# A change to a kernel

A Trainium2 kernel in Tile. Each change is traced through the code before it is run; then its result is given, and at the end why.

## The inputs

From the reference program:

~~~python
D_MODEL = 2048
BATCH = 1
SEQ = 512
DEPTH = 1
CHUNK = 64
Q_BLOCK = 128
D_SSM = D_MODEL // 2
SSD_HEADDIM = 64
SSD_HEADS = D_SSM // SSD_HEADDIM
SSD_GROUPS = 2
SSD_STATE = 128
SSD_CONV = 4
SSD_CONV_DIM = D_SSM + 2 * SSD_GROUPS * SSD_STATE
MLA_V = 128
MLA_HEADS = (D_MODEL - D_SSM) // MLA_V
MLA_NOPE = 128
MLA_ROPE = 64
MLA_Q_RANK = 512
MLA_KV_RANK = 256
ROPE_THETA = 10000.0
D_IN_PROJ = D_SSM + SSD_CONV_DIM + SSD_HEADS + MLA_Q_RANK + MLA_KV_RANK + MLA_ROPE
D_FF = 5632
FFN_CONV = 3
PLE_DIM = 256
NORM_EPS = 1e-6
kernel_name = "hybrid_ssd_mla_convffn_ple_block"
~~~

The reference program's inputs, by name, type and shape:

~~~text
x: float32 [1, 512, 2048]
p: float32 [1, 1, 512, 256]
positions: int32 [1, 512]
mix_norm_w: float32 [1, 2048]
w_in: float32 [1, 2048, 3408]
conv_w: float32 [1, 4, 1536]
conv_b: float32 [1, 1536]
dt_bias: float32 [1, 16]
a_log: float32 [1, 16]
d_skip: float32 [1, 16]
ssd_norm_w: float32 [1, 1024]
q_a_norm_w: float32 [1, 512]
w_q_b: float32 [1, 512, 1536]
kv_a_norm_w: float32 [1, 256]
w_kv_b: float32 [1, 256, 2048]
w_out: float32 [1, 2048, 2048]
ffn_norm_w: float32 [1, 2048]
w_ffn_up: float32 [1, 2048, 11264]
ffn_conv_w: float32 [1, 3, 11264]
ffn_conv_b: float32 [1, 11264]
w_ffn_down: float32 [1, 5632, 2048]
ple_norm_w: float32 [1, 2048]
w_ple_gate: float32 [1, 2048, 2048]
b_ple_gate: float32 [1, 2048]
w_ple_proj: float32 [1, 256, 2048]
ple_post_norm_w: float32 [1, 2048]
final_norm_w: float32 [2048]
~~~

## The kernel

This version passes the check below.

~~~python
import math
from contextlib import ExitStack
import concourse.bass as bass
import concourse.tile as tile
from concourse import mybir
from concourse._compat import with_exitstack
F32 = mybir.dt.float32
F32R = mybir.dt.float32r
I32 = mybir.dt.int32
AF = mybir.ActivationFunctionType
ALU = mybir.AluOpType
AX = mybir.AxisListType
P = 128
S = 512
NT = S // P
DM = 2048
KT = DM // P
D_SSM = 1024
NH = 16
HD = 64
CH = 64
NST = 128
QR = 512
KVR = 256
MH = 8
NOPE = 128
ROPE = 64
VD = 128
DFF = 5632
PLE = 256
EPS = 1e-6
SCALE = 1.0 / math.sqrt(NOPE + ROPE)
BIG = 3.0e38
PI = 3.1415925
RND = 12582912.0
INV710 = 0.0014084508238220826
D710 = 6.0288706728107443e-05
INV2PI = 0.15915494309189535
C2A = 6.28125
C2B = 0.0019350051879882812
C2C = 3.019915981956753e-07
_LAYOUT = [
    ("ident", 128), ("mixg", 16), ("ones", 128), ("mhalf", 4),
    ("strict", 128), ("tri", 128), ("minmask", 128), ("freq", 1), ("sgn", 1),
    ("ffng", 16), ("pleg", 16), ("qag", 4), ("kvag", 2), ("ssdg", 8),
    ("convw", 48), ("convb", 12), ("dskip", 8), ("dtb", 1), ("alog", 1),
    ("fcw", 264), ("fcb", 88),
]
_OFF = {}
_o = 0
for _n, _w in _LAYOUT:
    _OFF[_n] = (_o, _w)
    _o += _w
NCONST = _o
NEARLY = 128 + 16 + 128 + 4
@with_exitstack
def block_kernel(ctx, tc, ins, out, dbg=None, stop=None):
    nc = tc.nc
    PS = bass.MemoryType.PSUM
    x, p, positions, consts = ins["x"], ins["p"], ins["positions"], ins["consts"]
    w_in, w_q_b, w_kv_b, w_out = ins["w_in"], ins["w_q_b"], ins["w_kv_b"], ins["w_out"]
    w_up, w_down = ins["w_ffn_up"], ins["w_ffn_down"]
    w_gate, w_proj = ins["w_ple_gate"], ins["w_ple_proj"]
    cpool = ctx.enter_context(tc.tile_pool(name="cpool", bufs=1))
    small = ctx.enter_context(tc.tile_pool(name="small", bufs=1))
    wpool = ctx.enter_context(tc.tile_pool(name="wpool", bufs=1))
    spool = ctx.enter_context(tc.tile_pool(name="spool", bufs=64))
    dpool = ctx.enter_context(tc.tile_pool(name="dpool", bufs=1, space=bass.MemoryType.DRAM))
    psum = ctx.enter_context(tc.tile_pool(name="psum", bufs=8, space=PS))
    cnt = [0]
    def nm(s):
        cnt[0] += 1
        return f"{s}_{cnt[0]}"
    def slot(name, dt=F32):
        return spool.tile([P, 512], dt, tag="s", name=nm(name))
    def bank(name):
        return psum.tile([P, 512], F32, tag="ps", name=nm(name))
    def tiny(name, w=4, bufs=6):
        return small.tile([P, w], F32, tag=f"t{w}_{bufs}", name=nm(name), bufs=bufs)
    def D(name, ap):
        if dbg is not None:
            dbg(nc, name, ap)
    cst = cpool.tile([P, NCONST], F32, name="cst")
    nc.scalar.dma_start(cst[:, :NEARLY], consts[:, :NEARLY])
    def C(name, a=0, b=None):
        o, w = _OFF[name]
        return cst[:, o + a:o + (w if b is None else b)]
    ident = C("ident")
    ones = C("ones")
    onesr = cpool.tile([P, P], F32R, name="onesr")
    nc.vector.tensor_copy(onesr, ones)
    def shaped(t, shape):
        if len(shape) == 2:
            return t[:, :shape[0] * shape[1]].rearrange("p (a b) -> p a b", a=shape[0])
        return t[:, :shape[0]]
    def wload(src, shape):
        raw = wpool.tile([P, 1024], F32, tag="raw", name=nm("raw"), bufs=3)
        v = shaped(raw, shape)
        nc.sync.dma_start(v, src)
        return v
    def wparts(shape):
        hi = wpool.tile([P, 1024], F32R, tag="hi", name=nm("whi"), bufs=3)
        lo = wpool.tile([P, 1024], F32R, tag="lo", name=nm("wlo"), bufs=3)
        return shaped(hi, shape), shaped(lo, shape)
    def wsplit(src, shape):
        raw = wload(src, shape)
        hi, lo = wparts(shape)
        nc.scalar.copy(hi, raw)
        nc.vector.tensor_tensor(lo, raw, hi.bitcast(F32), ALU.subtract)
        return hi, lo
    def wunit(w, k0, nk, c0, ncol):
        return wsplit(w[k0 * P:(k0 + nk) * P, c0:c0 + ncol].rearrange("(k p) c -> p k c", p=P),
                      (nk, ncol))
    class Stream:
        def __init__(self, specs):
            self.specs, self.i = specs, 0
            self.nxt = wunit(*specs[0])
        def get(self):
            cur = self.nxt
            self.i += 1
            self.nxt = wunit(*self.specs[self.i]) if self.i < len(self.specs) else None
            return cur
    def acc3(ps, a, b, first, last):
        nc.tensor.matmul(ps, a[0], b[0], start=first, stop=False)
        nc.tensor.matmul(ps, a[0], b[1], start=False, stop=False)
        nc.tensor.matmul(ps, a[1], b[0], start=False, stop=last)
    def cols(w, k, m):
        return w[0][:, k, m * P:(m + 1) * P], w[1][:, k, m * P:(m + 1) * P]
    def split(src, name, new=None):
        hi = (new or slot)(name + "h", F32R)
        lo = (new or slot)(name + "l", F32R)
        nc.scalar.copy(hi, src)
        nc.vector.tensor_tensor(lo, src, hi.bitcast(F32), ALU.subtract)
        return hi, lo
    def split_gain(src, g, name):
        hi = slot(name + "h", F32R)
        lo = slot(name + "l", F32R)
        nc.scalar.activation(hi, src, AF.Copy, scale=g)
        nc.vector.scalar_tensor_tensor(lo, src, g, hi.bitcast(F32), ALU.mult, ALU.subtract)
        return hi, lo
    class SumSq:
        def __init__(self, name):
            self.name, self.n, self.acc = name, 0, None
        def add(self, src):
            sq = slot(self.name + "sq")
            nc.scalar.activation(sq, src, AF.Square)
            if self.n == 0:
                self.acc = sq
            else:
                nc.gpsimd.tensor_tensor(self.acc, self.acc, sq, ALU.add)
            self.n += 1
        def tok(self, dim):
            ps = bank(self.name + "ss")
            for t in range(NT):
                nc.tensor.matmul(ps[:, t:t + 1], self.acc[:, t * P:(t + 1) * P], ones[:, 0:1],
                                 start=True, stop=True)
            ms = tiny("ms")
            nc.vector.tensor_scalar(ms, ps[:, :NT], 1.0 / dim, EPS, ALU.mult, ALU.add)
            self.rt = tiny("rt")
            nc.gpsimd.tensor_tensor(self.rt, ms, C("mhalf"), ALU.pow)
            return self.rt
        def diag(self):
            hi = small.tile([P, NT], F32R, tag="rth", name=nm("rth"), bufs=2)
            lo = tiny("rtl")
            nc.vector.tensor_copy(hi, self.rt)
            nc.vector.tensor_tensor(lo, self.rt, hi.bitcast(F32), ALU.subtract)
            self.dg = []
            for v in (hi.bitcast(F32), lo):
                d = slot("dg", F32R)
                nc.vector.tensor_tensor(d.rearrange("p (t q) -> p t q", t=NT),
                                        ident.unsqueeze(1).to_broadcast([P, NT, P]),
                                        v.unsqueeze(2).to_broadcast([P, NT, P]), ALU.mult)
                self.dg.append(d)
        def bcast(self):
            pb = bank(self.name + "bc")
            for i in range(2):
                nc.tensor.matmul(pb, onesr, self.dg[i], start=i == 0, stop=i == 1)
            rb = slot(self.name + "rb")
            nc.scalar.copy(rb, pb)
            return rb
    def drive(main, filler):
        debt = 0.0
        for wait in main:
            debt += wait
            while debt > 0.0 and filler is not None:
                d = next(filler, None)
                if d is None:
                    filler = None
                else:
                    debt -= d
    xd = dpool.tile([KT, P, S], F32, name="xd")
    ph1 = ctx.enter_context(ExitStack())
    ext = ph1.enter_context(tc.tile_pool(name="ext1", bufs=1))
    def eslot(name, dt=F32):
        return ext.tile([P, 512], dt, tag="e", name=nm(name), bufs=8)
    xg = []
    n0 = SumSq("n0")
    idle = slot("idle", mybir.dt.bfloat16)
    nc.vector.memset(idle, 0.0)
    nc.scalar.activation(slot("idle")[:, :8], idle[:, :8], AF.Copy, scale=0.0)
    pwarm = bank("warm")
    for _ in range(8):
        nc.tensor.matmul(pwarm, idle[:, :P], idle, start=True, stop=True)
    psA = [bank(f"pa{m}") for m in range(7)]
    wA = []
    xr = [None]
    def prep_x(kt):
        if kt == 0:
            xr[0] = shaped(wpool.tile([P, 1024], F32, tag="raw", name=nm("raw"), bufs=3), (NT, 256))
            for i in range(2):
                nc.sync.dma_start(xr[0][:, :, i * P:(i + 1) * P],
                                  x[:, i * P:(i + 1) * P].rearrange("(t p) f -> p t f", p=P))
        elif kt % 2 == 0:
            xr[0] = wload(x[:, kt * P:(kt + 2) * P].rearrange("(t p) f -> p t f", p=P), (NT, 256))
        pt = bank("xt")
        for t in range(NT):
            nc.tensor.transpose(pt[:, t * P:(t + 1) * P], xr[0][:, t, (kt % 2) * P:(kt % 2 + 1) * P], ident)
        xg.append(split_gain(pt, C("mixg", kt, kt + 1), "xg"))
        xt = slot("xt")
        nc.vector.tensor_copy(xt, pt)
        nc.gpsimd.dma_start(xd[kt], xt)
        n0.add(xt)
    def prep_w(kt):
        raw = wload(w_in[kt * P:(kt + 1) * P, 2560:3408], (848,))
        hi, lo = wparts((848,))
        for a, b, o in (((0, 256, 16), (256, 832, 16)) if kt == 0 else ((0, 832, 16),)) + ((832, 848, -832),):
            nc.scalar.copy(hi[:, a:b], raw[:, a + o:b + o])
            nc.vector.tensor_tensor(lo[:, a:b], raw[:, a + o:b + o], hi[:, a:b].bitcast(F32), ALU.subtract)
        wA.append((hi, lo))
    lead = 3
    nx = nw = 0
    for kt in range(KT):
        while nx < min(KT, kt + 1 + min(lead, kt + 1)):
            prep_x(nx)
            nx += 1
        while nw < min(KT, kt + 2):
            prep_w(nw)
            nw += 1
        if kt == 3:
            nc.sync.dma_start(cst[:, NEARLY:], consts[:, NEARLY:])
        if kt == KT - 1:
            n0.tok(DM)
            n0.diag()
        hi, lo = wA[kt]
        for m in range(7):
            if kt == KT - 1 and m == 5:
                rb0 = n0.bcast()
            c0, c1 = m * P, min(848, (m + 1) * P)
            acc3(psA[m][:c1 - c0], (hi[:, c0:c1], lo[:, c0:c1]), xg[kt], kt == 0, kt == KT - 1)
    order = [4, 5, 0, 1, 2, 3] + [-4, -3, -2, -1]
    st = Stream([(w_in, u * 4, 4, 1024 + g * 256, 256) for g in order for u in range(4)])
    nq, nk = SumSq("nq"), SumSq("nk")
    qa, kva = [], []
    for m in range(6):
        t = slot("qa")
        nc.vector.tensor_tensor(t, psA[m], rb0, ALU.mult)
        (qa if m < 4 else kva).append(t)
        (nq if m < 4 else nk).add(t)
    kd = slot("kd")
    nc.vector.tensor_tensor(kd[:80], psA[6][:80], rb0[:80], ALU.mult)
    D("qa", qa[0])
    D("kd", kd[:80])
    def softplus_dt():
        dta = slot("dta")
        nc.gpsimd.memset(dta[:64], 0.0)
        xb = slot("xb")
        nc.vector.tensor_copy(xb[:16], kd[64:80])
        nc.vector.tensor_scalar(xb[:16], xb[:16], C("dtb")[:16], None, ALU.add)
        ax = slot("ax")
        nc.vector.scalar_tensor_tensor(ax[:16], xb[:16], -1.0, xb[:16], ALU.mult, ALU.max)
        ex = slot("ex")
        nc.scalar.activation(ex[:16], ax[:16], AF.Exp, scale=-1.0)
        ea = tiny("ea", 1)
        nc.scalar.activation(ea[:16], C("alog")[:16], AF.Exp)
        den = slot("den")
        nc.vector.tensor_scalar(den[:16], ex[:16], 2.0, None, ALU.add)
        nc.vector.reciprocal(den[:16], den[:16])
        nc.vector.tensor_tensor(ex[:16], ex[:16], den[:16], ALU.mult)
        nc.vector.tensor_tensor(den[:16], ex[:16], ex[:16], ALU.mult)
        pl = ax
        nc.vector.tensor_scalar(pl[:16], den[:16], 1.0 / 17, None, ALU.mult)
        for c in (15, 13, 11, 9, 7, 5, 3):
            nc.vector.scalar_tensor_tensor(pl[:16], pl[:16], 1.0 / c, den[:16], ALU.add, ALU.mult)
        nc.vector.scalar_tensor_tensor(pl[:16], pl[:16], 1.0, ex[:16], ALU.add, ALU.mult)
        nc.vector.tensor_scalar(xb[:16], xb[:16], 0.0, None, ALU.max)
        nc.vector.scalar_tensor_tensor(dta[:16], pl[:16], 2.0, xb[:16], ALU.mult, ALU.add)
        nc.vector.tensor_scalar(dta[32:48], dta[:16], ea[:16], -1.0, ALU.mult, ALU.mult)
        D("dta", dta[:64])
        return dta
    dta = softplus_dt()
    xs = ext.tile([P, 8, S], F32, tag="big", name="xs", bufs=1)
    bc = {}
    zt = [None] * 8
    conv_done = set()
    def conv_x(j, ps):
        u = slot("u")
        nc.vector.tensor_tensor(u, ps, rb0, ALU.mult)
        o = slot("cv")
        cw = C("convw", j * 4, j * 4 + 4)
        nc.scalar.activation(o, u, AF.Identity, scale=cw[:, 3:4], bias=C("convb", j, j + 1))
        for d in (1, 2, 3):
            nc.vector.scalar_tensor_tensor(o[:, d:], u[:, :S - d], cw[:, 3 - d:4 - d], o[:, d:],
                                           ALU.mult, ALU.add)
        if j < 8:
            dst = xs[:, j]
        else:
            dst = slot("bc")
            bc[j - 8] = dst
        nc.scalar.activation(dst, o, AF.Silu)
        conv_done.add(j)
    def in_proj_rest():
        for g in order:
            ps = [bank("pd"), bank("pd")]
            for u in range(4):
                w = st.get()
                for m in range(2):
                    for k in range(4):
                        acc3(ps[m], cols(w, k, m), xg[u * 4 + k], u == 0 and k == 0, u == 3 and k == 3)
                if u == 3:
                    for m in range(2):
                        if g >= 0:
                            conv_x(g * 2 + m, ps[m])
                        else:
                            j = (g + 4) * 2 + m
                            zt[j] = slot("z")
                            nc.vector.tensor_tensor(zt[j], ps[m], rb0, ALU.mult)
                yield 5.2
    def rope_tables():
        posi = slot("posi", I32)
        nc.sync.dma_start(posi, positions[0:1, :].to_broadcast([P, S]))
        ang = slot("ang")
        nc.vector.tensor_copy(ang, posi)
        nc.vector.tensor_scalar(ang, ang, C("freq"), None, ALU.mult)
        q1 = slot("q1")
        nc.vector.tensor_scalar(q1, ang, INV710, RND, ALU.mult, ALU.add)
        nc.vector.tensor_scalar(q1, q1, RND, None, ALU.subtract)
        q1h = slot("q1h", F32R)
        nc.vector.tensor_copy(q1h, q1)
        q1l = slot("q1l")
        nc.vector.tensor_tensor(q1l, q1, q1h.bitcast(F32), ALU.subtract)
        nc.vector.scalar_tensor_tensor(ang, q1h.bitcast(F32), -710.0, ang, ALU.mult, ALU.add)
        nc.vector.scalar_tensor_tensor(ang, q1l, -710.0, ang, ALU.mult, ALU.add)
        nc.vector.tensor_scalar(q1, q1, D710, None, ALU.mult)
        q3 = slot("q3")
        nc.vector.tensor_tensor(q3, ang, q1, ALU.add)
        nc.vector.tensor_scalar(q3, q3, INV2PI, RND, ALU.mult, ALU.add)
        nc.vector.tensor_scalar(q3, q3, RND, None, ALU.subtract)
        for cc in (C2A, C2B, C2C):
            nc.vector.scalar_tensor_tensor(ang, q3, -cc, ang, ALU.mult, ALU.add)
        nc.vector.tensor_tensor(ang, ang, q1, ALU.add)
        nc.vector.tensor_scalar(ang, ang, PI, -PI, ALU.min, ALU.max)
        sint, cost = slot("sint"), slot("cost")
        nc.scalar.activation(sint, ang, AF.Sin)
        nc.scalar.activation(cost, ang, AF.Sin, scale=0.5)
        nc.vector.tensor_tensor(cost, cost, cost, ALU.mult)
        nc.vector.tensor_scalar(cost, cost, -2.0, 1.0, ALU.mult, ALU.add)
        nc.vector.tensor_scalar(sint, sint, C("sgn"), None, ALU.mult)
        return sint, cost
    def rotate(dst, src, rows, co, si):
        tmp = slot("rt")
        for b0 in range(0, rows, 64):
            nc.vector.tensor_tensor(tmp[b0:b0 + 32], src[b0 + 32:b0 + 64], si[b0 + 32:b0 + 64], ALU.mult)
            nc.vector.tensor_tensor(tmp[b0 + 32:b0 + 64], src[b0:b0 + 32], si[b0:b0 + 32], ALU.mult)
        nc.vector.tensor_tensor(dst[:rows], src[:rows], co[:rows], ALU.mult)
        nc.vector.tensor_tensor(dst[:rows], dst[:rows], tmp[:rows], ALU.add)
    A = {}
    def mla_prep():
        yield 15.0
        nq.tok(QR)
        A["rk_t"] = nk.tok(KVR)
        yield 5.0
        nq.diag()
        nk.diag()
        yield 3.0
        A["rq"] = nq.bcast()
        A["rk"] = nk.bcast()
        yield 2.0
        sint, cost = rope_tables()
        yield 15.0
        kr = slot("kr")
        rotate(kr, kd, 64, cost, sint)
        nc.vector.tensor_copy(kr[64:128], kr[:64])
        A["kr"] = kr
        A["krh"], A["krl"] = split(kr, "kr")
        D("kr", kr)
        A["cosq"], A["sinq"] = slot("cosq"), slot("sinq")
        nc.vector.tensor_tensor(A["cosq"], cost, A["rq"], ALU.mult)
        nc.vector.tensor_tensor(A["sinq"], sint, A["rq"], ALU.mult)
        yield 7.0
    def mla_split():
        A["kg"] = [split_gain(kva[j], C("kvag", j, j + 1), "kg") for j in range(2)]
        yield 0.0
        A["qg"] = [split_gain(qa[j], C("qag", j, j + 1), "qg") for j in range(4)]
        yield 3.0
    dense = in_proj_rest()
    drive(mla_prep(), dense)
    while not conv_done.issuperset((8, 9, 10, 11, 0, 1, 2, 3)):
        next(dense)
    D("xs", xs[:, 0])
    D("b0", bc[0])
    dtt = small.tile([P, 4, 64], F32, name="dtt")
    cda = small.tile([P, 8, 16], F32, name="cda")
    dtt = small.tile([P, NT, 64], F32, name="dtt")
    cda = small.tile([P, NT, 16], F32, name="cda")
    adh = small.tile([P, NT, 16], F32R, name="adh")
    adl = small.tile([P, NT, 16], F32, name="adl")
    strictr = cpool.tile([P, P], F32R, name="strictr")
    def ssd_setup():
        yield 5.0
        pdt = bank("pdt")
        for q in range(NT):
            nc.tensor.transpose(pdt[:, q * 64:(q + 1) * 64], dta[:64, q * P:(q + 1) * P], ident[:64, :64])
        nc.vector.tensor_copy(dtt, pdt[:, :256].rearrange("p (q c) -> p q c", q=NT))
        nc.vector.tensor_copy(adh, dtt[:, :, 32:48])
        nc.vector.tensor_tensor(adl, dtt[:, :, 32:48], adh.bitcast(F32), ALU.subtract)
        nc.vector.tensor_copy(strictr, C("strict"))
        yield 3.0
        pcd = bank("pcd")
        for q in range(1, NT - 1):
            nc.tensor.matmul(pcd[:, q * 16:(q + 1) * 16], ones, dtt[:, q, 32:48], start=True, stop=True)
        nc.scalar.activation(cda[:, 1:NT - 1], pcd[:, 16:(NT - 1) * 16].rearrange("p (c h) -> p c h", h=16), AF.Exp)
    def h3(t, h=8):
        return t.rearrange("p (h d) -> p h d", h=h)
    def ssd_group(g):
        G = {}
        cb_, cc_ = bc[g], bc[2 + g]
        hst = [None]
        hs = slice(g * 8, g * 8 + 8)
        def seg_a(q):
            cs = slice(q * P, (q + 1) * P)
            v = G[q] = {}
            if q > 0:
                ab = v["ab"] = eslot("ab")
                nc.gpsimd.tensor_copy(h3(ab), dtt[:, q, 32 + g * 8:40 + g * 8].unsqueeze(2).to_broadcast([P, 8, HD]))
            v["rh"] = []
            for hh in range(2):
                for i, part in enumerate((adh.bitcast(F32), adl)):
                    t = eslot("rh", F32R)
                    h0 = g * 8 + hh * 4
                    eng = nc.vector if i == 0 else nc.gpsimd
                    eng.tensor_tensor(h3(t, 4), part[:, q, h0:h0 + 4].unsqueeze(2).to_broadcast([P, 4, P]),
                                      C("tri").unsqueeze(1).to_broadcast([P, 4, P]), ALU.mult)
                    v["rh"].append(t)
            px = bank("px")
            for j in range(4):
                nc.tensor.transpose(px[:, j * P:(j + 1) * P], xs[:, g * 4 + j, cs], ident)
            pb = bank("pb")
            nc.tensor.transpose(pb[:, :P], cb_[:, cs], ident)
            nc.tensor.matmul(pb[:, P:2 * P], cb_[:, cs], cc_[:, cs], start=True, stop=True)
            xdt = v["xdt"] = slot("xdt")
            nc.vector.tensor_tensor(h3(xdt), h3(px), dtt[:, q, hs].unsqueeze(2).to_broadcast([P, 8, HD]), ALU.mult)
            bt = v["bt"] = small.tile([P, P], F32, tag="bt", name=nm("bt"), bufs=2)
            nc.scalar.copy(bt, pb[:, :P])
            cbm = v["cbm"] = small.tile([P, P], F32, tag="cbm", name=nm("cbm"), bufs=2)
            nc.vector.tensor_tensor(cbm, pb[:, P:2 * P], C("tri"), ALU.mult)
        def seg_b(q):
            v = G[q]
            v["el"] = []
            if q < NT - 1:
                xdd = v["xdd"] = slot("xdd")
            for hh in range(2):
                pg = bank("pg")
                for i in range(2):
                    nc.tensor.matmul(pg, strictr, v["rh"][hh * 2 + i], start=i == 0, stop=i == 1)
                el = slot("el")
                nc.scalar.activation(el, pg, AF.Exp)
                if q < NT - 1:
                    hc = slice(hh * 256, hh * 256 + 256)
                    nc.vector.tensor_tensor(h3(xdd[:, hc], 4), h3(v["xdt"][:, hc], 4),
                                            h3(el, 4)[:, :, P - 1:P].to_broadcast([P, 4, HD]), ALU.mult)
                nc.vector.tensor_tensor(h3(el, 4), h3(el, 4), v["cbm"].unsqueeze(1).to_broadcast([P, 4, P]),
                                        ALU.mult)
                v["el"].append(el)
            if q > 0:
                pe = bank("pe")
                for j in range(4):
                    nc.tensor.matmul(pe[:, j * P:(j + 1) * P], v["ab"][:, j * P:(j + 1) * P], C("tri"),
                                     start=True, stop=True)
                ec = v["ec"] = slot("ec")
                nc.scalar.activation(ec, pe, AF.Exp)
        def seg_c(q):
            v = G[q]
            if q > 0:
                po = v["po"] = bank("po")
                for j in range(4):
                    nc.tensor.matmul(po[:, j * P:(j + 1) * P], hst[0][:, j * P:(j + 1) * P],
                                     cc_[:, q * P:(q + 1) * P], start=True, stop=True)
            if q < NT - 1:
                hn = slot("hst")
                if q > 0:
                    nc.vector.tensor_tensor(h3(hn), h3(hst[0]), cda[:, q, hs].unsqueeze(2).to_broadcast([P, 8, HD]),
                                            ALU.mult)
                pst = bank("pst")
                nc.tensor.matmul(pst, v["bt"], v["xdd"], start=True, stop=True)
                if q > 0:
                    nc.vector.tensor_tensor(hn, pst, hn, ALU.add)
                else:
                    nc.scalar.copy(hn, pst)
                hst[0] = hn
            py = v["py"] = bank("py")
            for h in range(8):
                nc.tensor.matmul(py[(h % 2) * 64:(h % 2) * 64 + 64, (h // 2) * P:(h // 2 + 1) * P],
                                 v["xdt"][:, h * HD:(h + 1) * HD], v["el"][h // 4][:, (h % 4) * P:(h % 4 + 1) * P],
                                 start=True, stop=True)
            xv = xs[:, g * 4:g * 4 + 4, q * P:(q + 1) * P]
            nc.gpsimd.tensor_tensor(xv, xv, C("dskip", g * 4, g * 4 + 4).unsqueeze(2).to_broadcast([P, 4, P]),
                                    ALU.mult)
            if q > 0:
                yt = slot("yt")
                nc.vector.tensor_tensor(yt, v["po"], v["ec"], ALU.mult)
                nc.vector.tensor_tensor(yt, py, yt, ALU.add)
                nc.gpsimd.tensor_tensor(xv, xv, h3(yt, 4), ALU.add)
            else:
                nc.vector.tensor_tensor(xv, h3(py, 4), xv, ALU.add)
            del G[q]
        seg_a(0)
        yield 4.0
        seg_b(0)
        yield 3.0
        for q in range(NT):
            if q < NT - 1:
                seg_a(q + 1)
            yield 4.0
            seg_c(q)
            if q < NT - 1:
                yield 1.5
                seg_b(q + 1)
                yield 3.0
    y_parts = {}
    def gate_norm(g):
        ny = SumSq("ny")
        js = range(g * 4, g * 4 + 4)
        for j in js:
            nc.scalar.activation(zt[j], zt[j], AF.Silu)
        for j in js:
            nc.vector.tensor_tensor(zt[j], zt[j], xs[:, j], ALU.mult)
            ny.add(zt[j])
        yield 2.0
        ny.tok(512)
        ny.diag()
        yield 4.0
        rb = ny.bcast()
        for j in js:
            nc.vector.tensor_tensor(zt[j], zt[j], rb, ALU.mult)
            y_parts[j] = split_gain(zt[j], C("ssdg", j, j + 1), "ys")
        yield 4.0
    drive(ssd_setup(), dense)
    for g in range(2):
        while not conv_done.issuperset(range(g * 4, g * 4 + 4)):
            next(dense)
        drive(ssd_group(g), dense)
    while zt[3] is None:
        next(dense)
    drive(gate_norm(0), dense)
    drive(mla_split(), dense)
    for _ in dense:
        pass
    D("y", xs[:, 0])
    D("y7", xs[:, 7])
    rq, rk, rk_t, kg, kr, krh, krl, cosq, sinq, qg = [
        A[n] for n in ("rq", "rk", "rk_t", "kg", "kr", "krh", "krl", "cosq", "sinq", "qg")]
    ym = [None]
    def mla_weights(hp):
        wq = []
        for u in range(2):
            raw = wload(w_q_b[u * 256:(u + 1) * 256, hp * 384:(hp + 1) * 384]
                        .rearrange("(k p) c -> p k c", p=P), (2, 384))
            hi, lo = wparts((2, 384))
            for a, b, w, o in ((0, 256, 128, 0), (256, 384, 64, 128)):
                for k in range(2):
                    rv = raw[:, k].rearrange("p (h c) -> p h c", h=2)[:, :, o:o + w]
                    hv = hi[:, k, a:b].rearrange("p (h c) -> p h c", h=2)
                    lv = lo[:, k, a:b].rearrange("p (h c) -> p h c", h=2)
                    nc.scalar.copy(hv, rv)
                    nc.vector.tensor_tensor(lv, rv, hv.bitcast(F32), ALU.subtract)
            wq.append((hi, lo))
        return wq
    def mla_pair(hp):
        qn, kn, kf, qf, qst = [], [], [], [], []
        wkv = wunit(w_kv_b, 0, 2, hp * 512, 512)
        for m in range(2):
            ps = bank("pk")
            for kt in range(2):
                acc3(ps, cols(wkv, kt, 2 * m), kg[kt], kt == 0, kt == 1)
            t = slot("kf")
            nc.vector.tensor_tensor(t, ps, rk, ALU.mult)
            kf.append(t)
            kn.append(split(t, "kn"))
        wq = mla_weights(hp)
        for m in range(3):
            ps = bank("pq")
            for kt in range(4):
                acc3(ps, cols(wq[kt // 2], kt % 2, m), qg[kt], kt == 0, kt == 3)
            t = slot("qf")
            if m < 2:
                nc.vector.tensor_tensor(t, ps, rq, ALU.mult)
            else:
                rotate(t, ps, 128, cosq, sinq)
            qf.append(t)
            if m < 2:
                qn.append(split(t, "qn"))
                continue
            for i in range(2):
                r, o = slice(i * 64, i * 64 + 64), slice(64 - i * 64, 128 - i * 64)
                st_ = slot("qs", F32R)
                nc.scalar.copy(st_[r], t[r])
                nc.vector.tensor_tensor(st_[o], t[r], st_[r].bitcast(F32), ALU.subtract)
                qst.append(st_)
        wv = [t.rearrange("p k (h c) -> p k h c", h=2)[:, :, :, P:] for t in wkv]
        vh, vl = eslot("vh", F32R), eslot("vl", F32R)
        v2 = eslot("v2", F32R)
        vf = eslot("vf")
        vp = []
        for t in range(NT):
            ps = bank("pv")[:, :256]
            for kt in range(2):
                acc3(ps, (kg[kt][0][:, t * P:(t + 1) * P], kg[kt][1][:, t * P:(t + 1) * P]),
                     (wv[0][:, kt], wv[1][:, kt]), kt == 0, kt == 1)
            rkt = rk_t[:, t:t + 1]
            if t < 3:
                hi, lo = (vh[:, t * 256:(t + 1) * 256], vl[:, t * 256:(t + 1) * 256]) if t < 2 \
                    else (v2[:, :256], v2[:, 256:])
                nc.scalar.activation(hi, ps, AF.Copy, scale=rkt)
                nc.vector.scalar_tensor_tensor(lo, ps, rkt, hi.bitcast(F32), ALU.mult, ALU.subtract)
                vp.append((hi, lo))
            else:
                nc.scalar.activation(vf[:, :256], ps, AF.Copy, scale=rkt)
                vp.append(vf[:, :256])
        if hp == 0:
            D("qn", qf[0])
            D("qr", qf[2])
            D("kn", kf[0])
            D("v3", vp[3])
        yield 5.0
        prob = {}
        def scores(i):
            rr = slice(i * 64, i * 64 + 64)
            for qb in range(NT):
                qs = slice(qb * P, (qb + 1) * P)
                n = (qb + 1) * P
                ps = bank("psc")
                if qb == 0:
                    nc.tensor.matmul(ps[:, :n], qf[i][:, qs], kf[i][:, :n], start=True, stop=False)
                    nc.tensor.matmul(ps[:, :n], qf[2][rr, qs], kr[rr, :n], start=False, stop=True)
                else:
                    acc3(ps[:, :n], (qn[i][0][:, qs], qn[i][1][:, qs]),
                         (kn[i][0][:, :n], kn[i][1][:, :n]), True, False)
                    nc.tensor.matmul(ps[:, :n], qst[i][:, qs], krh[:, :n], start=False, stop=False)
                    nc.tensor.matmul(ps[:, :n], qst[i][rr, qs], krl[rr, :n], start=False, stop=True)
                nc.vector.tensor_tensor(ps[:, qb * P:n], ps[:, qb * P:n], C("minmask"), ALU.min)
                mx = tiny("mx", 1, 8)
                nc.vector.reduce_max(mx, ps[:, :n], AX.X)
                nc.vector.tensor_scalar(mx, mx, -SCALE, None, ALU.mult)
                pr = slot("pr")
                sm = tiny("sm", 1, 8)
                nc.scalar.activation(pr[:, :n], ps[:, :n], AF.Exp, scale=SCALE, bias=mx, accum_out=sm)
                rs = tiny("rs", 1, 8)
                nc.vector.reciprocal(rs, sm)
                nc.vector.tensor_scalar(pr[:, :n], pr[:, :n], rs, None, ALU.mult)
                prob[i, qb] = pr
        pt_parts = {}
        def transposes(i):
            for kb in range(NT):
                pt = bank("pt")
                for qb in range(kb, NT):
                    nc.tensor.transpose(pt[:, qb * P:(qb + 1) * P], prob[i, qb][:, kb * P:(kb + 1) * P], ident)
                cs = slice(kb * P, S)
                if kb < 3:
                    ph, pl = slot("ph", F32R), slot("pl", F32R)
                    nc.scalar.copy(ph[:, cs], pt[:, cs])
                    nc.vector.tensor_tensor(pl[:, cs], pt[:, cs], ph[:, cs].bitcast(F32), ALU.subtract)
                    pt_parts[i, kb] = (ph, pl)
                else:
                    pf = small.tile([P, P], F32, tag="pf", name=nm("pf"), bufs=2)
                    nc.scalar.copy(pf, pt[:, cs])
                    pt_parts[i, kb] = pf
        def values(i):
            pv = bank("po")
            hc = slice(i * P, (i + 1) * P)
            for kb in range(NT):
                cs = slice(kb * P, S)
                pp = pt_parts[i, kb]
                if kb < 3:
                    acc3(pv[:, cs], (vp[kb][0][:, hc], vp[kb][1][:, hc]), (pp[0][:, cs], pp[1][:, cs]),
                         kb == 0, False)
                else:
                    nc.tensor.matmul(pv[:, cs], vp[kb][:, hc], pp, start=False, stop=True)
            j = hp * 2 + i
            if j == 0:
                ym[0] = ext.tile([P, 8, S], F32R, tag="big", name="ymh", bufs=1)
            hi, lo = ym[0][:, j], slot("ymlo", F32R)
            nc.scalar.copy(hi, pv)
            nc.vector.tensor_tensor(lo, pv, hi.bitcast(F32), ALU.subtract)
            y_parts[8 + j] = (hi, lo)
        scores(0)
        yield 5.0
        scores(1)
        yield 2.0
        transposes(0)
        yield 4.0 if hp else 10.0
        values(0)
        transposes(1)
        yield 6.0
        values(1)
    xT = [None] * KT
    def w_out_gen(half, st, done):
        for cu in range(8):
            ps = [bank("pw"), bank("pw")]
            for u in range(2):
                w = st.get()
                for m in range(2):
                    for k in range(4):
                        acc3(ps[m], cols(w, k, m), y_parts[half * 8 + u * 4 + k], u == 0 and k == 0,
                             u == 1 and k == 3)
                if u == 1:
                    for m in range(2):
                        j = cu * 2 + m
                        if xT[j] is None:
                            xT[j] = slot("xT")
                            nc.sync.dma_start(xT[j], xd[j])
                        nc.vector.tensor_tensor(xT[j], ps[m], xT[j], ALU.add)
                        done(j)
                yield 5.2
    def w_out_specs(half):
        return [(w_out, half * 8 + u * 4, 4, cu * 256, 256) for cu in range(8) for u in range(2)]
    pnd = dpool.tile([NT, 4, P, 512], F32, name="pnd")
    prs = small.tile([P, NT], F32, name="prs")
    def proj_gen():
        praw = wload(p.rearrange("(t p) f -> p t f", p=P), (NT, 256))
        pp = []
        for k in range(2):
            pt = bank("ppt")
            for t in range(NT):
                nc.tensor.transpose(pt[:, t * P:(t + 1) * P], praw[:, t, k * P:(k + 1) * P], ident)
            pp.append(split(pt, "pT"))
        yield 1.7
        pss = small.tile([P, NT, 4], F32, name="pss")
        for nb in range(4):
            w = wunit(w_proj, 0, 2, nb * 512, 512)
            for t in range(NT):
                ts = slice(t * P, (t + 1) * P)
                ps = bank("pp")
                for k in range(2):
                    acc3(ps, (pp[k][0][:, ts], pp[k][1][:, ts]), (w[0][:, k], w[1][:, k]), k == 0, k == 1)
                pr = slot("prj")
                nc.scalar.copy(pr, ps)
                nc.gpsimd.dma_start(pnd[t, nb], pr)
                nc.scalar.activation(pr, ps, AF.Square, accum_out=pss[:, t, nb:nb + 1])
            yield 5.2
        ms = tiny("ms")
        nc.vector.reduce_sum(ms, pss, AX.X)
        nc.vector.tensor_scalar(ms, ms, 1.0 / DM, EPS, ALU.mult, ALU.add)
        nc.gpsimd.tensor_tensor(prs, ms, C("mhalf"), ALU.pow)
    def chain(*gens):
        for g in gens:
            yield from g
    def mla():
        for hp in range(4):
            yield from mla_pair(hp)
    main = mla()
    gn = gate_norm(1)
    next(gn)
    next(main)
    next(gn)
    next(main)
    next(gn)
    fill = chain(w_out_gen(0, Stream(w_out_specs(0)), lambda j: None), proj_gen())
    drive(main, fill)
    for _ in fill:
        pass
    n1 = SumSq("n1")
    xg = [None] * KT
    def renorm(j, gname, nsum):
        xg[j] = split_gain(xT[j], C(gname, j, j + 1), "xg")
        nsum.add(xT[j])
    NCK = DFF // 512
    def up_specs(c):
        return [(w_up, u * 4, 4, part * DFF + c * 512 + h * 256, 256)
                for h in range(2) for part in range(2) for u in range(4)]
    def down_specs(c):
        return [(w_down, c * 4, 4, cu * 256, 256) for cu in range(8)]
    specs = w_out_specs(1) + up_specs(0)
    for c in range(NCK):
        specs += (up_specs(c + 1) if c + 1 < NCK else []) + down_specs(c)
    specs += [(w_gate, u * 2, 2, nb * 512, 512) for nb in range(4) for u in range(8)]
    st = Stream(specs)
    for _ in w_out_gen(1, st, lambda j: renorm(j, "ffng", n1)):
        pass
    D("x1", xT[5])
    ph1.close()
    ph2 = ctx.enter_context(ExitStack())
    ext2 = ph2.enter_context(tc.tile_pool(name="ext2", bufs=1))
    def fslot(name, dt=F32):
        return ext2.tile([P, 512], dt, tag="f", name=nm(name), bufs=16)
    rbf = [None]
    def ffn_conv(t, ps):
        u = fslot("u")
        nc.vector.tensor_tensor(u, ps, rbf[0], ALU.mult)
        o = fslot("o")
        cw = C("fcw", t * 3, t * 3 + 3)
        nc.scalar.activation(o, u, AF.Identity, scale=cw[:, 2:3], bias=C("fcb", t, t + 1))
        for d in (1, 2):
            nc.vector.scalar_tensor_tensor(o[:, d:], u[:, :S - d], cw[:, 2 - d:3 - d], o[:, d:],
                                           ALU.mult, ALU.add)
        return o
    def ffn_up(c):
        gp = []
        for h in range(2):
            pss = []
            for part in range(2):
                ps = [bank("pu"), bank("pu")]
                for u in range(4):
                    w = st.get()
                    for m in range(2):
                        for k in range(4):
                            acc3(ps[m], cols(w, k, m), xg[u * 4 + k], u == 0 and k == 0, u == 3 and k == 3)
                    if c == 0 and h == 0 and part == 1:
                        if u == 0:
                            n1.tok(DM)
                            n1.diag()
                        elif u == 1:
                            rbf[0] = n1.bcast()
                pss.append(ps)
            for m in range(2):
                t = c * 4 + h * 2 + m
                a = ffn_conv(t, pss[0][m])
                b = ffn_conv(44 + t, pss[1][m])
                nc.scalar.activation(a, a, AF.Silu)
                nc.vector.tensor_tensor(a, a, b, ALU.mult)
                gp.append(split(a, "g"))
                if t == 0:
                    D("g0", a)
        return gp
    n2 = SumSq("n2")
    def ffn_down(c, gp, last):
        for cu in range(8):
            w = st.get()
            for m in range(2):
                j = cu * 2 + m
                ps = bank("pn")
                for k in range(4):
                    acc3(ps, cols(w, k, m), gp[k], k == 0, k == 3)
                nc.vector.tensor_tensor(xT[j], ps, xT[j], ALU.add)
                if last:
                    renorm(j, "pleg", n2)
    gp = ffn_up(0)
    for c in range(NCK):
        gn = ffn_up(c + 1) if c + 1 < NCK else None
        ffn_down(c, gp, c == NCK - 1)
        gp = gn
    D("x2", xT[5])
    ph2.close()
    ext3 = ctx.enter_context(tc.tile_pool(name="ext3", bufs=1))
    bcs = []
    for name in ("ple_post_norm_w", "b_ple_gate", "final_norm_w"):
        b = ext3.tile([P, DM], F32, name=name)
        nc.sync.dma_start(b, ins[name][0:1, :].to_broadcast([P, DM]))
        bcs.append(b)
    pwb, bgb, fwb = bcs
    fss = small.tile([P, NT, 4], F32, name="fss")
    fms = small.tile([P, NT], F32, name="fms")
    xk, pn = {}, {}
    def x_back(nb, t):
        px = bank("pxt")
        for j in range(4):
            nc.tensor.transpose(px[:, j * P:(j + 1) * P], xT[nb * 4 + j][:, t * P:(t + 1) * P], ident)
        xk[t, nb] = slot("xk")
        nc.scalar.copy(xk[t, nb], px)
    def embed(nb, t):
        cs = slice(nb * 512, (nb + 1) * 512)
        pn[t, nb] = slot("pn")
        nc.sync.dma_start(pn[t, nb], pnd[t, nb])
        nc.vector.scalar_tensor_tensor(pn[t, nb], pn[t, nb], prs[:, t:t + 1], pwb[:, cs], ALU.mult, ALU.mult)
    rt2 = [None]
    gts = {}
    def gate_a(t, nb, ps):
        gt = gts[t, nb] = ext3.tile([P, 512], F32, tag="gt", name=nm("gt"), bufs=4)
        nc.vector.scalar_tensor_tensor(gt, ps, rt2[0][:, t:t + 1], bgb[:, nb * 512:(nb + 1) * 512],
                                       ALU.mult, ALU.add)
        nc.scalar.activation(gt, gt, AF.Sigmoid)
    def gate_b(t, nb):
        cs = slice(nb * 512, (nb + 1) * 512)
        gt, o = gts[t, nb], pn[t, nb]
        nc.vector.tensor_tensor(o, gt, o, ALU.mult)
        nc.vector.tensor_tensor(o, xk[t, nb], o, ALU.add)
        nc.scalar.activation(gt, o, AF.Square, accum_out=fss[:, t, nb:nb + 1])
        if nb < 3:
            nc.gpsimd.tensor_tensor(o, o, fwb[:, cs], ALU.mult)
        if nb == 2:
            nc.vector.reduce_sum(fms[:, t:t + 1], fss[:, t, :3], AX.X)
            nc.vector.tensor_scalar(fms[:, t:t + 1], fms[:, t:t + 1], 1.0 / DM, EPS, ALU.mult, ALU.add)
    frs = {}
    def final_a(t):
        ms = tiny("fm", 1, 4)
        nc.vector.tensor_scalar(ms, fss[:, t, 3:4], 1.0 / DM, fms[:, t:t + 1], ALU.mult, ALU.add)
        frs[t] = tiny("fr", 1, 4)
        nc.gpsimd.tensor_tensor(frs[t], ms, C("mhalf", 0, 1), ALU.pow)
    def final_b(t, nb):
        cs = slice(nb * 512, (nb + 1) * 512)
        o, fr = pn[t, nb], frs[t]
        if nb == 3:
            nc.vector.scalar_tensor_tensor(o, o, fr, fwb[:, cs], ALU.mult, ALU.mult)
        elif nb == 2 and t == NT - 1:
            nc.vector.tensor_scalar(o, o, fr, None, ALU.mult)
        else:
            nc.scalar.activation(o, o, AF.Copy, scale=fr)
        (nc.scalar if nb == 1 and t == NT - 1 else nc.sync).dma_start(out[t * P:(t + 1) * P, cs], o)
    def gate_mm(ps, t, w, kt):
        ts = slice(t * P, (t + 1) * P)
        acc3(ps, (xg[kt][0][:, ts], xg[kt][1][:, ts]), (w[0][:, kt % 2], w[1][:, kt % 2]),
             kt == 0, kt == KT - 1)
    for nb in range(4):
        ps = [bank("pg") for _ in range(NT)]
        late = 3 if nb == 3 else 0
        for u in range(8 - late):
            w = st.get()
            for k in range(2):
                for t in range(NT):
                    gate_mm(ps[t], t, w, u * 2 + k)
            if nb == 0 and u >= 1 and u <= 4:
                for t in range(NT):
                    x_back(u - 1, t)
            if nb == 0 and u == 5:
                rt2[0] = n2.tok(DM)
            if u == 4:
                for t in range(NT):
                    embed(nb, t)
        if late:
            ws = [st.get() for _ in range(late)]
            with tc.manual_schedule():
                for t in range(NT):
                    for i, w in enumerate(ws):
                        for k in range(2):
                            gate_mm(ps[t], t, w, (8 - late + i) * 2 + k)
                    gate_a(t, nb, ps[t])
                    if t > 0:
                        for i in (3, 0, 1):
                            final_b(t - 1, i)
                    gate_b(t, nb)
                    if t > 0:
                        final_b(t - 1, 2)
                    final_a(t)
                for i in (2, 0, 1, 3):
                    final_b(NT - 1, i)
        else:
            for t in range(NT):
                gate_a(t, nb, ps[t])
            for t in range(NT):
                gate_b(t, nb)
_INV_FREQ = [
    1.0, 0.7498942017555237, 0.5623413324356079, 0.4216965138912201,
    0.3162277638912201, 0.23713737726211548, 0.17782793939113617, 0.1333521455526352,
    0.10000000149011612, 0.0749894231557846, 0.05623413249850273, 0.04216964915394783,
    0.03162277489900589, 0.023713737726211548, 0.017782794311642647, 0.013335213996469975,
    0.009999999776482582, 0.007498942315578461, 0.005623413249850273, 0.0042169648222625256,
    0.003162277629598975, 0.0023713738191872835, 0.0017782794311642647, 0.0013335214462131262,
    0.0010000000474974513, 0.0007498941849917173, 0.000562341301701963, 0.0004216965171508491,
    0.0003162277571391314, 0.00023713737027719617, 0.00017782794020604342, 0.0001333521504420787,
]
_W = ["w_in", "w_q_b", "w_kv_b", "w_out", "w_ffn_up", "w_ffn_down", "w_ple_gate", "w_ple_proj"]
def _arrays(inputs):
    import numpy as np
    a = {k: np.ascontiguousarray(v) for k, v in inputs.items()}
    f = np.float32
    def cols(v):
        return v.reshape(-1, P).T
    def pad(v):
        o = np.zeros((P, v.shape[1]), f)
        o[:v.shape[0]] = v
        return o
    i, j = np.arange(P)[:, None], np.arange(P)[None, :]
    fr = np.array(_INV_FREQ, f)
    parts = {
        "ident": np.eye(P, dtype=f),
        "ones": np.ones((P, P), f),
        "mhalf": np.full((P, 4), -0.5, f),
        "strict": (i > j).astype(f),
        "tri": (i <= j).astype(f),
        "minmask": np.where((i < CH) & (j >= CH), -BIG, BIG).astype(f),
        "freq": np.tile(fr, 4)[:, None],
        "sgn": np.where((np.arange(P) % 64) < 32, 1.0, -1.0).astype(f)[:, None],
        "mixg": cols(a["mix_norm_w"]), "ffng": cols(a["ffn_norm_w"]), "pleg": cols(a["ple_norm_w"]),
        "qag": cols(a["q_a_norm_w"]), "kvag": cols(a["kv_a_norm_w"]), "ssdg": cols(a["ssd_norm_w"]),
        "convw": a["conv_w"].reshape(4, 12, P).transpose(2, 1, 0).reshape(P, 48),
        "convb": cols(a["conv_b"]),
        "dskip": np.repeat(a["d_skip"].reshape(8, 2), HD, axis=1).T,
        "dtb": pad(a["dt_bias"].reshape(16, 1)), "alog": pad(a["a_log"].reshape(16, 1)),
        "fcw": a["ffn_conv_w"].reshape(3, 88, P).transpose(2, 1, 0).reshape(P, 264),
        "fcb": cols(a["ffn_conv_b"]),
    }
    d = {"consts": np.ascontiguousarray(np.concatenate([parts[n] for n, _ in _LAYOUT], axis=1))}
    d["x"] = a["x"].reshape(S, DM)
    d["p"] = a["p"].reshape(S, PLE)
    d["positions"] = a["positions"].reshape(1, S)
    for k in _W:
        d[k] = a[k].reshape(a[k].shape[1:])
    d["b_ple_gate"] = a["b_ple_gate"].reshape(1, DM)
    d["ple_post_norm_w"] = a["ple_post_norm_w"].reshape(1, DM)
    d["final_norm_w"] = a["final_norm_w"].reshape(1, DM)
    return d
def kernel(**inputs):
    import numpy as _np
    import concourse.bacc as _bacc
    import concourse.tile as _tile
    from concourse import mybir as _mybir
    from concourse.bass_utils import run_bass_kernel_spmd as _run
    nc = _bacc.Bacc("TRN2", target_bir_lowering=False, num_devices=1)
    arrays, aps = {}, {}
    for name, a in _arrays(inputs).items():
        arrays[f"in_{name}_dram"] = a
        aps[name] = nc.dram_tensor(f"in_{name}_dram", a.shape, _mybir.dt.from_np(a.dtype),
                                   kind="ExternalInput").ap()
    out = nc.dram_tensor("out_0_dram", (S, DM), F32, kind="ExternalOutput").ap()
    with _tile.TileContext(nc) as tc:
        block_kernel(tc, aps, out)
    r = _run(nc, [arrays], core_ids=[0])
    return r.results[0]["out_0_dram"].reshape(1, S, DM)
~~~

## The check

Each version is built for the chip and then run in the instruction-level simulator with its race detector on. The run must end, and the outputs must be finite and agree with the reference within bounds. A version can fail by a data race, a semaphore race, a deadlock, NaN or inf, wrong values, a read of memory that it has not written, or a refusal by the build. The simulator fills memory that was never written with NaN and refuses most reads of bytes that still belong to an earlier tile. Tile gives a tile its slot at its first write; tiles of one tag take their slots in the order in which the code first writes them, while other ready work may be reordered; a deadlock over slots is found when the kernel is built.

## Change 1, to the kernel above

~~~diff
--- before.py
+++ after.py
@@ -64,7 +64,7 @@
     cpool = ctx.enter_context(tc.tile_pool(name="cpool", bufs=1))
     small = ctx.enter_context(tc.tile_pool(name="small", bufs=1))
     wpool = ctx.enter_context(tc.tile_pool(name="wpool", bufs=1))
-    spool = ctx.enter_context(tc.tile_pool(name="spool", bufs=64))
+    spool = ctx.enter_context(tc.tile_pool(name="spool", bufs=54))
     dpool = ctx.enter_context(tc.tile_pool(name="dpool", bufs=1, space=bass.MemoryType.DRAM))
     psum = ctx.enter_context(tc.tile_pool(name="psum", bufs=8, space=PS))
     cnt = [0]
~~~

### Trace

1. The diff has one hunk: `spool` goes from `bufs=64` to `bufs=54`. It affects every `slot(...)` tile, all `[P, 512]` with tag "s". The PSUM banks, `eslot` (8), `fslot` (16), `wpool` and `small` keep their counts. No index, shape or operand changes.

2. Space: the pool shrinks by 10 x 2 KiB per partition, so SBUF room closes at once.

3. Which slots stay live after the first phase? `xg.append(split_gain(...))` runs 16 times and takes 2 slots each, giving 32. `in_proj_rest` reads all of them in every group, and `order` has 10 groups of 4 units, 40 units in all. So all 32 stay held until the matmuls of the last group, g = -1, units 37 to 40.

4. In the first phase, 32 plus `xt`, the `sq` pair, the idle tiles and two `dg` tiles is about 40. Then come `rb0`, `qa` (4), `kva` (2), `kd`, the `nq`/`nk` accumulators and the softplus temporaries. 32+1+4+2+1+2 = 42, and `dta`, `xb`, `ax`, `ex`, `den` make 47. This fits in 54.

5. How far is `dense` at the SSD part? The waits of `mla_prep` sum to 47, so 10 units of 5.2 run. The `while not conv_done.issuperset(...)` loop goes on to 16, the end of the group g = 1. `ssd_setup` waits 8, so 2 more run: 18. `ssd_group(0)` therefore starts with 22 units outstanding, and the later groups still read every `xg`.

6. Slots held throughout `ssd_group(0)`:
- `xg` 32.
- `rb0` 1, read by each later `conv_x` and z evacuation.
- `qa` 4 and `kva` 2, read in `mla_split`, driven after both SSD groups.
- `rq`, `rk` 2, and `cosq`, `sinq` 2, read in `mla_pair`.
- `kr`, `krh`, `krl` 3, read in `scores`.
- `bc` 4: `bc[0]` and `bc[2]` serve this group, `bc[1]` and `bc[3]` the next.

The sum is 50. `kd`, `dta`, `cost`, `sint` and the norm temporaries are past their last reader and are not counted. That leaves 4 slots of 54, where the old count left 14.

7. First trip. `seg_a(0)` writes `xdt`: 51. `seg_b(0)` writes `xdd` and two `el`: 54. `seg_a(1)` then writes its `xdt`, the 55th. Is this already fatal? `py` of q = 0 reads only `v["xdt"]` and `v["el"]`, both ready, and `pst` reads `bt` and `xdd`. Both go to PSUM banks that can be had among the 8. If that ready work is moved forward, the slots of q = 0 come free, so this place alone is possible but not certain.

8. Next trip, `seg_b(1)`. Suppose everything of q = 0 has drained and the conv temporaries `u` and `o` are free. Still live are `xdt` of q = 1 (51) and `hst[0]` from `seg_c(0)` (52), which `seg_c(1)` reads in the `po` matmuls and the `cda` product. Then `xdd` is first written by the hh = 0 multiply (53), after the first `el` is written by its Exp. That first `el` makes 54. At hh = 1, `el = slot("el")` and its Exp need a 55th slot.

9. Can any holder be released before that Exp?
- `xdd` is released by `matmul(pst, v["bt"], v["xdd"])`, which also needs the columns 256:512, computed from the second `el`.
- The first `el` and `xdt` are released by the `py` matmuls; heads 4 to 7 read `v["el"][1]`, the missing tile, so `xdt` stays held. The first `el` could go early after heads 0 to 3, if `py` gets its bank.
- `hst[0]` needs the `cda` product, which writes `hn`, a later tile of the tag.

The second line corrects the strict claim: one `el` may come free by an early `py`.

10. Does that rescue last? After the second `el`, `ec` for q = 1 and `xdt` for q = 2 are due before `hn`. With the first `el` gone, `xdt`, `hst[0]`, `xdd` and the second `el` fill 54. Heads 4 to 7 and `pst` can then free `xdt`, `el` and `xdd`, leaving 51. `ec`, the next `xdt`, `hn` and `yt` reach 55; `hn` releases `hst[0]` before `yt` is needed. So group 0 passes only with heavy hoisting.

11. `ssd_group(0)` waits 36.5, so 8 units: 26 at its end. In group 1, `bc[0]` and `bc[2]` are gone (48), `zt[0]`, `zt[1]` come at unit 28 (50) and `zt[2]`, `zt[3]` at unit 32, after `seg_a(3)`: 52. Before `seg_c(2)`, `hst[0]`, `ec` of q = 2 and `xdt` of q = 3 are also held; `ec` waits for `yt`, behind `hn`. That is 55 even with `xdt`, `xdd` and both `el` of q = 2 freed. The `xg` readers of g = -1 need banks allotted behind this group's `py`, `pg` and others, whose evacuation needs these slots. Nothing closes the cycle.

12. `ext`, PSUM and the later phases add no other fault before this point. Slot waits guard reuse, so a shortage gives no stale data. Step 11 dominates on every order, and steps 7 to 8 may meet it earlier. The forecast is a slot deadlock found at the build.

Verdict before the run: it deadlocks (chance of passing: 3 in 100).

### Result

The version deadlocked.

~~~text
DeadlockException: Deadlock detected!
Tile rh_376_1980 (needed by I-1981, InstTensorTensor from kernel.py::441) is waiting for a slot of tag 'e' of pool 'ext1' (bufs=8); all of that tag's slots are held by ab_345_1844, ab_373_1974, rh_346_1846, rh_347_1848, rh_348_1850, rh_349_1852, rh_374_1976, rh_375_1978.
Tile el_342_1833 (needed by I-1834, InstActivation from kernel.py::466) is waiting for a slot of tag 's' of pool 'spool' (bufs=54); all of that tag's slots are held by bc_200_1057, bc_203_1066, bc_240_1254, bc_243_1263, cosq_248_1276, el_340_1826, hst_335_1807, kr_244_1265, krh_246_1272, krl_247_1273, n0rb_155_837, nkrb_220_1124, nqrb_218_1119, qa_159_851, qa_161_855, qa_163_860, qa_165_865, qa_167_870, qa_169_874, sinq_249_1277, xdd_338_1822, xdt_327_1769, xgh_100_525, xgh_109_571, xgh_117_615, xgh_126_661, xgh_134_705, xgh_13_108, xgh_18_122, xgh_30_178, xgh_35_193, xgh_44_239, xgh_49_254, x [cut]
Tile whi_422_2192 (needed by I-2194, InstTensorCopy from kernel.py::108) is waiting for a slot of tag 'hi' of pool 'wpool' (bufs=3); all of that tag's slots are held by whi_384_2000, whi_404_2091, whi_407_2121.
Tile raw_469_2386 (needed by I-2387, InstDMACopy from kernel.py::99) is waiting for a slot of tag 'raw' of pool 'wpool' (bufs=3); all of that tag's slots are held by raw_421_2190, raw_429_2235, raw_446_2295.
If the tiles on a line above must be live at the same time, raise bufs= for their tag or give some of them another tag.
  line 1014, in kernel: with _tile.TileContext(nc) as tc:
~~~

## Why change 1 failed

Another version passed the same check. Against the failing version:

~~~diff
--- before.py
+++ after.py
@@ -64,7 +64,7 @@
     cpool = ctx.enter_context(tc.tile_pool(name="cpool", bufs=1))
     small = ctx.enter_context(tc.tile_pool(name="small", bufs=1))
     wpool = ctx.enter_context(tc.tile_pool(name="wpool", bufs=1))
-    spool = ctx.enter_context(tc.tile_pool(name="spool", bufs=54))
+    spool = ctx.enter_context(tc.tile_pool(name="spool", bufs=58))
     dpool = ctx.enter_context(tc.tile_pool(name="dpool", bufs=1, space=bass.MemoryType.DRAM))
     psum = ctx.enter_context(tc.tile_pool(name="psum", bufs=8, space=PS))
     cnt = [0]
~~~

The slots of tag "s" run out in group 0, inside `seg_b(1)`. Long-lived tiles already hold 50: 32 `xg`, six `qa`/`kva` tiles, four `bc`, `rb0`, `rq`, `rk`, `cosq`, `sinq`, `kr`, `krh`, `krl`. The message adds xdt_327, hst_335, xdd_338 and el_340: 54. el_342, the `el` of hh = 1, needs a 55th. The chunk is inferred: xdd_338 follows hst_335 by three names, which fits `seg_c(0)` with no `yt`.

None of the four can leave. `nc.tensor.matmul(pst, v["bt"], v["xdd"]` reads all of xdd, whose second half needs el_342. The `py` matmuls would release xdt and el_340, but `pst` is first written before `py` in tag "ps", so `py` waits too. hst_335 needs the `cda` product, which first writes the later tile `hn`. The 32 `xg` stay for the outstanding `in_proj_rest` groups. The rule comes from the check's description: tiles of one tag are first written in code order. The 'e', 'hi' and 'raw' lines are likely consequences.

`bufs=58` gives four more: el_342, `ec`, the next `xdt` and `hn` make 58 without an early release, after which `hst[0]` can go. That cures the shortage here.

On a chip. The build stops while the instructions are being ordered, so no program exists and nothing reaches a chip.

The trace in hindsight. The forecast was right. Steps 6 and 8 decided it: the 50 and the four extra holders match the message exactly.

Step 9, "one `el` may come free by an early `py`", is false: its condition, that `py` gets its bank, cannot be met, because `py` is first written after `pst`, which needs the whole xdd and so the second `el`.

Step 10 builds on it; "group 0 passes only with heavy hoisting" is false, since that hoisting is barred and the message stops in group 0 with all four `bc` held.

Step 11's "Nothing closes the cycle" concerns group 1, never reached: not run at 54. Step 12's "Step 11 dominates on every order" is false; step 8's place comes first.

The result settles step 7's doubt: the q = 0 tiles did drain. The passing version has 58 slots for the place in step 11.

To carry over. When `bufs` of a shared tag is cut, count the long-lived holders at the tightest first write, then test each possible release against the first-write order of the other tags, PSUM included.
